# A change to a kernel

A Trainium2 kernel in raw Bass. Each change is traced through the code before it is run; then its result is given, and at the end why.

## The inputs

From the reference program:

~~~python
D_MODEL = 1024
BATCH = 1
SEQ = 256
DEPTH = 1
DEC_BATCH = 1
DEC_SEQ = 2048
PAST_LEN = 128
N_ATTN_HEADS = 4
QK_DIM = 64
V_DIM = 2 * QK_DIM
ATTN_WIDTH = N_ATTN_HEADS * V_DIM
QK_WIDTH = N_ATTN_HEADS * 2 * QK_DIM
N_FOURIER_GROUPS = 4
FOURIER_GROUP_DIM = 128
FOURIER_WIDTH = N_FOURIER_GROUPS * FOURIER_GROUP_DIM
MIX_WIDTH = ATTN_WIDTH + FOURIER_WIDTH
IN_WIDTH = 2 * QK_WIDTH + ATTN_WIDTH + FOURIER_WIDTH
D_FF = -(-8 * D_MODEL // (3 * 256)) * 256
ROPE_THETA = 10000.0
Q_BLOCK = 128
LN_EPS = 1e-5
ALPHA = (2 * DEPTH) ** 0.25
BETA = (8 * DEPTH) ** -0.25
N_MOD = 6
kernel_name = 'hymba_fnet_diffattn_deepnorm_encoder'
_drawn_inputs = setup_inputs
def setup_inputs(seed: int = 0) -> dict:
    key = jax.random.key(seed)
    ks = jax.random.split(key, 24)
    nrm = lambda k, shape, s: jax.random.normal(k, shape, jnp.float32) * s
    w_in = nrm(ks[4], (DEPTH, D_MODEL, IN_WIDTH), D_MODEL ** -0.5)
    v_scale = jnp.concatenate([jnp.ones((2 * QK_WIDTH,), jnp.float32),
                               jnp.full((ATTN_WIDTH,), BETA, jnp.float32),
                               jnp.ones((FOURIER_WIDTH,), jnp.float32)])
    w_in = w_in * v_scale
    return {
        'x_prompt': nrm(ks[0], (BATCH, SEQ, D_MODEL), 1.0),
        'x_sample': nrm(ks[1], (DEC_BATCH, DEC_SEQ, D_MODEL), 1.0),
        'c_prompt': nrm(ks[2], (BATCH, D_MODEL), 1.0),
        'c_sample': nrm(ks[3], (DEC_BATCH, D_MODEL), 1.0),
        'w_ada': nrm(ks[5], (DEPTH, D_MODEL, N_MOD * D_MODEL), 0.1 * D_MODEL ** -0.5),
        'b_ada': nrm(ks[6], (DEPTH, N_MOD * D_MODEL), 0.01),
        'w_in': w_in,
        'lambda_q1': nrm(ks[7], (DEPTH, QK_DIM), 0.1),
        'lambda_k1': nrm(ks[8], (DEPTH, QK_DIM), 0.1),
        'lambda_q2': nrm(ks[9], (DEPTH, QK_DIM), 0.1),
        'lambda_k2': nrm(ks[10], (DEPTH, QK_DIM), 0.1),
        'subln_g': 1.0 + nrm(ks[11], (DEPTH, V_DIM), 0.02),
        'w_fourier': nrm(ks[12], (DEPTH, N_FOURIER_GROUPS, FOURIER_GROUP_DIM, FOURIER_GROUP_DIM), FOURIER_GROUP_DIM ** -0.5),
        'w_out': nrm(ks[13], (DEPTH, MIX_WIDTH, D_MODEL), BETA * MIX_WIDTH ** -0.5),
        'ln1_g': 1.0 + nrm(ks[14], (DEPTH, D_MODEL), 0.02),
        'ln1_b': nrm(ks[15], (DEPTH, D_MODEL), 0.02),
        'w_gate': nrm(ks[16], (DEPTH, D_MODEL, D_FF), BETA * D_MODEL ** -0.5),
        'w_up': nrm(ks[17], (DEPTH, D_MODEL, D_FF), BETA * D_MODEL ** -0.5),
        'w_down': nrm(ks[18], (DEPTH, D_FF, D_MODEL), BETA * D_FF ** -0.5),
        'ln2_g': 1.0 + nrm(ks[19], (DEPTH, D_MODEL), 0.02),
        'ln2_b': nrm(ks[20], (DEPTH, D_MODEL), 0.02),
    }
def setup_inputs(seed=0):
    import zlib
    import numpy as np
    out = dict(_drawn_inputs(seed))
    spreads = {}
    factors = {'lambda_q1': 31.712,
     'lambda_k1': 49.64,
     'lambda_q2': 24.467,
     'lambda_k2': 38.392,
     'subln_g': 61.69,
     'ln1_g': 23.651,
     'ln1_b': 23.459,
     'ln2_g': 23.545,
     'ln2_b': 24.214,
     'w_gate': 4.852,
     'w_up': 4.733,
     'w_down': 4.731}
    for name, (base, spread) in spreads.items():
        noise = np.random.default_rng([zlib.crc32(name.encode()), seed]).standard_normal(out[name].shape)
        drawn = base * np.exp(spread * noise) if base else spread * noise
        out[name] = __import__('jax').numpy.asarray(drawn.astype(out[name].dtype))
    for name, factor in factors.items():
        out[name] = (out[name] * factor).astype(out[name].dtype)
    return out
~~~

## The kernel

This version passes the check below. Parts that the changes do not touch are left out, as marked.

~~~python
from contextlib import ExitStack
import math
import concourse.bass as bass
from concourse import mybir
F32 = mybir.dt.float32
F32R = mybir.dt.float32r
ALU = mybir.AluOpType
ACT = mybir.ActivationFunctionType
AX_X = mybir.AxisListType.X
P = 128
D = 1024
KD = D // P
PROMPT, SAMPLE = 256, 2048
PT, ST = PROMPT // P, SAMPLE // P
NT = PT + ST
HEADS, QK, MAPS = 4, 64, 2
# ... lines 17 to 20 left out
FT = FF // P
# ... lines 22 to 25 left out
BLOCK_TILES = 6
# ... lines 27 to 36 left out
    def sem(self, name):
        self.sems.append(self.nc.alloc_semaphore(f"{self.tag}_{name}"))
        return self.sems[-1]
# ... lines 40 to 65 left out
def w_in_piece(n):
    return n % KD, slice(n // KD * 512, (n // KD + 1) * 512)
LATER = (SH2 * D, SC2 * D, G1 * D, G2 * D)
def project(nc, keep, x, cT, w_ada, b_ada, lam_in, mod_rows, w_in, w_hi, rope, qs_d, ks_d, v_d, up_d, fold_d, b0_d, mid_d, q_landed, k_first, stored):
    with ExitStack() as ctx:
# ... lines 71 to 75 left out
        h_hi, h_lo = s.sb("h_hi", [P, 2, KD, P], F32R), s.sb("h_lo", [P, 2, KD, P], F32R)
# ... lines 77 to 103 left out
        cols = qk_tp[:, 0, 0, 0:4 * KD].rearrange("p (n r) -> p n r", r=2)
# ... lines 105 to 114 left out
        h_done, hhi_done, hlo_done = s.sem("h_done"), s.sem("hhi_done"), s.sem("hlo_done")
# ... lines 116 to 130 left out
        ORDER = list(range(PT, NT)) + list(range(PT))
# ... lines 132 to 141 left out
        def _(sp):
            def load_ada(u):
# ... lines 144 to 148 left out
                rows = slice(u % 2 * (D // 2), (u % 2 + 1) * (D // 2))
# ... lines 150 to 156 left out
            def load_attention():
                sp.wait_ge(qk_stored, 64 * ST)
                sp.wait_ge(chunk_done[0], NT)
                for i in range(4):
                    for part in range(2):
                        at = 4 * (i // 2) + i % 2 * 2
                        keys = slice(PROMPT + i % 2 * D, PROMPT + (i % 2 + 1) * D)
# ... lines 164 to 167 left out
            def store_qk(t):
                sp.wait_ge(qklo_done, t + 1)
                cols = slice(ORDER[t] * P, (ORDER[t] + 1) * P)
                for n, dram in ((0, qs_d), (1, ks_d)):
                    for part, tile in ((0, qk_hi), (1, qk_lo)):
                        sp.dma_start(dram[:, part].rearrange("h m c t -> (m c) h t")[:, :, cols],
# ... lines 174 to 187 left out
            def piece(n):
                if n >= NARROW + 8:
                    sp.wait_ge(w_lo_done, n - 7)
                elif n >= NARROW + 4:
                    sp.wait_ge(ada_w_used, KD)
                elif n >= 4:
                    sp.wait_ge(w_lo_done, n - 3)
                k, at = w_in_piece(n)
                place, landed, _ = raw_piece(n)
                sp.dma_start(place, w_in[k * P:(k + 1) * P, at]).then_inc(landed, 16)
# ... lines 198 to 253 left out
        def _(act):
            def split_h(t):
                act.wait_ge(h_done, t + 1)
                if t >= 2:
                    act.wait_ge(chunk_done[3], t - 1)
                nc.scalar.activation(h_hi[:, t % 2, :, :], h_raw[:], ACT.Copy).then_inc(hhi_done, 1)
# ... lines 260 to 264 left out
            def split_w(n):
                k, at = w_in_piece(n)
                place, landed, use = raw_piece(n)
                act.wait_ge(landed, 16 * use)
                nc.scalar.activation(w_hi[:, k, at], place, ACT.Copy).then_inc(w_hi_done, 1)
# ... lines 270 to 274 left out
            nc.scalar.activation(h_hi[:, 0, 0:KD // 2, :], h_raw[:, 0:KD // 2, :], ACT.Copy).then_inc(hhi_half, 1)
            act.wait_ge(h_done, 1)
            nc.scalar.activation(h_hi[:, 0, KD // 2:, :], h_raw[:, KD // 2:, :], ACT.Copy).then_inc(hhi_done, 1)
            for n in range(10, SPLIT_AHEAD):
                split_w(n)
            for t in range(NT):
                if t + 1 < NT:
                    split_h(t + 1)
# ... lines 283 to 297 left out
        def _(pool):
# ... lines 299 to 301 left out
            def split_l(t):
                pool.wait_ge(hhi_done, t + 1)
                if t >= 2:
                    pool.wait_ge(chunk_done[3], t - 1)
                nc.gpsimd.tensor_tensor(h_lo[:, t % 2, :, :], h_raw[:], h_hi[:, t % 2, :, :].bitcast(F32),
                                        ALU.subtract).then_inc(hlo_done, 1)
            def differences(k):
# ... lines 309 to 313 left out
                nc.gpsimd.tensor_tensor(pair[:, 1::2, :], u[:, 0::2, :], u[:, 1::2, :], ALU.subtract).then_inc(minus_done, 1)
            def fold_odd(k):
                pool.wait_ge(minus_done, k + 1)
                pool.wait_ge(plus_done, k + 1)
                nc.gpsimd.tensor_tensor(u[:, 2, :], pair[:, 1, :], pair[:, 3, :], ALU.subtract)
# ... lines 319 to 332 left out
            nc.gpsimd.tensor_tensor(h_lo[:, 0, 0:KD // 2, :], h_raw[:, 0:KD // 2, :], h_hi[:, 0, 0:KD // 2, :].bitcast(F32),
                                    ALU.subtract).then_inc(hlo_half, 1)
            pool.wait_ge(hhi_done, 1)
            nc.gpsimd.tensor_tensor(h_lo[:, 0, KD // 2:, :], h_raw[:, KD // 2:, :], h_hi[:, 0, KD // 2:, :].bitcast(F32),
                                    ALU.subtract).then_inc(hlo_done, 1)
# ... lines 338 to 352 left out
        def _(pe):
# ... lines 354 to 362 left out
            def products(c, k, slot):
                cols = slice(c * 512, (c + 1) * 512)
                nc.tensor.matmul(acc[:, c, :], h_hi[:, slot, k, :], w_hi[:, k, cols], start=(k == 0), stop=False)
                nc.tensor.matmul(acc[:, c, :], h_hi[:, slot, k, :], w_lo[:, k, cols], start=False, stop=False)
                return nc.tensor.matmul(acc[:, c, :], h_lo[:, slot, k, :], w_hi[:, k, cols], start=False,
# ... lines 368 to 402 left out
            for n in range(2 * KD):
                m = nc.tensor.transpose(cols[:, n, :], rows[:, n * P:(n + 1) * P], keep["ident"][0:2, 0:2])
            m.then_inc(cols_done, 1)
            pe.wait_ge(hlo_half, 1)
            for t in range(NT):
# ... lines 408 to 411 left out
                for c in range(4):
                    if t and c < 2:
                        pe.wait_ge(turned_done, 2 * t + c - 1)
                    elif t:
# ... lines 416 to 436 left out
        def _(dve):
            half = QK // 2
            def norm(t):
# ... lines 440 to 448 left out
                nc.vector.tensor_scalar(x_in[:, slot, :], x_in[:, slot, :], mv[:, slot, 0:1], mv[:, slot, 3:4],
                                        ALU.subtract, ALU.mult).then_inc(xn_done, 1)
# ... lines 451 to 461 left out
            def rotate(t, c):
# ... lines 463 to 466 left out
                src = acc[:, c, :].rearrange("p (m d) -> p m d", d=QK)
# ... lines 468 to 471 left out
                nc.vector.tensor_tensor(direct, src, table(0, 0, QK), ALU.mult)
                nc.vector.tensor_tensor(cross[:, :, 0:half], src[:, :, half:QK], table(1, 0, half), ALU.mult)
                nc.vector.tensor_tensor(cross[:, :, half:QK], src[:, :, 0:half], table(1, half, QK),
                                        ALU.mult).then_inc(turned_done, 1)
            def split_qk(t):
                dve.wait_ge(qkhi_done, t + 1)
                nc.vector.tensor_tensor(qk_lo[:], qk_tp[:], qk_hi[:].bitcast(F32), ALU.subtract).then_inc(qklo_done, 1)
            def fold_even(k):
# ... lines 480 to 486 left out
                nc.vector.tensor_tensor(u[:, 1, :], pair[:, 0, :], pair[:, 2, :], ALU.subtract).then_inc(even_done, 1)
# ... lines 488 to 502 left out
            def take_sums(n):
                dve.wait_ge(sums_done, n + 1)
                at = slice(4 * (n % 2), 4 * (n % 2) + 4)
# ... lines 506 to 510 left out
            def split_w(n):
                k, at = w_in_piece(n)
                dve.wait_ge(w_hi_done, n + 1)
                nc.vector.tensor_tensor(w_lo[:, k, at], raw_piece(n)[0], w_hi[:, k, at].bitcast(F32),
                                        ALU.subtract).then_inc(w_lo_done, 1)
# ... lines 516 to 523 left out
            def take_cols():
                dve.wait_ge(cols_done, 1)
                for n in range(2):
                    nc.vector.tensor_scalar(keep["mod"][:, n * KD:(n + 1) * KD, :], cols[:, n * KD:(n + 1) * KD, :],
# ... lines 528 to 537 left out
            nc.vector.tensor_tensor(lam_s[:, 4:5], lam_s[:, 3:4], lam_s[:, 2:3], ALU.subtract)
# ... lines 539 to 613 left out
def ring_order():
    place = {}
    for N in range(LAST_STEP):
        C = N - 2
        for g in range(4):
            for m in quads_with(turned_in, N) if g == 1 else ():
                place["y", m] = len(place)
            for m in quads_with(lambda m: turned_in(m) + 2, N) if g == 3 else ():
                place["z", m] = len(place)
            if 0 <= C < STEPS and g < w_items(C):
                place[C, g] = len(place)
    return place
# ... lines 626 to 629 left out
def load_queries(sp, w_hi, qs_d, m, landed):
    head, pair = divmod(m, ST // 2)
    cols = slice(PROMPT + pair * 2 * P, PROMPT + (pair + 1) * 2 * P)
    for form in range(2):
        for part in range(2):
            rows = slice((part ^ form) * QK, (part ^ form) * QK + QK)
            i = 4 * (m % 2) + 2 * form
            sp.dma_start(w_hi[rows, i:i + MAPS, 512:768].bitcast(F32),
                         qs_d[head, part].rearrange("m c t -> c m t")[:, :, cols]).then_inc(landed[m % 2], 16)
def attention(nc, keep, w_hi, q_landed, k_first, left, qs_d, ks_d, v_d, att_d, ahead, up_d, tab_p, w_f, chan):
    with ExitStack() as ctx:
        s = Scope(nc, ctx, "att")
        SC = QK ** -0.5
        HALF = ST // 2 * P
        place = ring_order()
# ... lines 645 to 702 left out
        def _(sp):
# ... lines 704 to 718 left out
            def load_prompt():
                sp.wait_ge(s_done, half_place(ST * 3, 0, 0))
                for part in range(2):
                    for form in range(2):
                        rows = slice((part ^ form) * QK, (part ^ form) * QK + QK)
# ... lines 724 to 731 left out
            for part in range(2):
                rows = slice(part * QK, (part + 1) * QK)
                for mp in range(MAPS):
                    sp.dma_start(k_p[rows, mp].bitcast(F32), ks_d[:, part, mp].rearrange("h c t -> c h t")[:, :, 0:PROMPT]).then_inc(p_landed, 16)
            for N in range(LAST_STEP + 1):
# ... lines 737 to 753 left out
                for m in quads_with(lambda m: turned_in(m) + 3, N):
                    sp.wait_ge(*split_of(m))
                    for part, tile in ((0, f_hi), (1, f_lo)):
                        src = tile[:, m % 2, :].bitcast(F32)
                        if is_prompt(last_of(m)):
                            i = 2 * (last_of(m) - SAMPLE_STEPS)
                            sp.dma_start(att_d[part, i:i + 2].rearrange("h c t -> c h t")[:, :, 0:PROMPT],
                                         src.rearrange("p (h t) -> p h t", h=2)).then_inc(stored[m % 2], 16)
                        else:
                            head, quarter = divmod(m, ST // 4)
                            cols = slice(PROMPT + quarter * 512, PROMPT + (quarter + 1) * 512)
                            sp.dma_start(att_d[part, head][:, cols], src).then_inc(stored[m % 2], 16)
# ... lines 766 to 769 left out
        def _(pe):
            def scores(N, mp, h):
# ... lines 772 to 774 left out
                if is_prompt(N):
                    if N == SAMPLE_STEPS and mp == 0:
                        pe.wait_ge(p_landed, 16 * 12)
                    for i in range(2):
                        head = 2 * (N - SAMPLE_STEPS) + i
                        for t in range(PT):
                            tokens = slice(t * P, (t + 1) * P)
# ... lines 782 to 784 left out
                else:
# ... lines 786 to 792 left out
                    tokens = slice(N % 2 * P, (N % 2 + 1) * P)
# ... lines 794 to 799 left out
            def turn(key, tiles):
                if place[key]:
                    pe.wait_ge(ring_read, place[key])
# ... lines 803 to 811 left out
            def sum_values(m, chunk):
                if chunk == 0:
                    N = last_of(m)
                    pe.wait_ge(ring_read, place[N, w_items(N) - 1] + 1)
# ... lines 816 to 819 left out
                    elif m % (ST // 4) == 0:
                        head = m // (ST // 4)
                        pe.wait_ge(v_landed[head % 2], 16 * (head // 2 + 1))
                if is_prompt(last_of(m)):
                    i, t = divmod(chunk, PT)
# ... lines 825 to 851 left out
        def _(act):
            def take(key):
                act.wait_ge(ring_full, place[key] + 1)
            def store_weights(C, item):
# ... lines 856 to 859 left out
                if is_prompt(C):
                    dst = w_p[:, m % 2, 2 * item:2 * item + 2, :].rearrange("p k (t q) -> p t k q", t=PT)
                    src = ring[:].rearrange("p (t k) q -> p t k q", t=PT)
                else:
                    dst = w[:, m % 2, 4 * item:4 * item + 4, C % 4 * P:(C % 4 + 1) * P]
                    src = ring[:]
                nc.scalar.activation(dst, src, ACT.Copy).then_inc(ring_read, 1)
            def exponential(N, mp, h):
# ... lines 868 to 873 left out
                if is_prompt(N):
                    act.wait_ge(bound_done, quad_of(N) - 1)
                    for i in range(4):
                        cols = slice(i * PROMPT, (i + 1) * PROMPT)
                        m = nc.scalar.activation(e[:, cols], sc[:, x % 3, cols], ACT.Exp, bias=bias[:, i:i + 1], scale=SC,
# ... lines 879 to 883 left out
            for N in range(LAST_STEP):
                C = N - 2
                for g in range(4):
                    for m in quads_with(turned_in, N) if g == 0 else ():
                        act.wait_ge(sum_done, m + 1)
                        if m >= 2:
                            act.wait_ge(ring_full, place["y", m - 2] + 1)
# ... lines 891 to 907 left out
        def _(pool):
# ... lines 909 to 920 left out
            def squares(m):
                pool.wait_ge(ring_read, place["y", m] + 1)
# ... lines 923 to 925 left out
            def rescale(m):
# ... lines 927 to 932 left out
                if m >= 2:
                    pool.wait_ge(ring_full, place["z", m - 2] + 1)
                nc.gpsimd.tensor_tensor(z[:, slot], y[:, slot], rstd[:, slot].unsqueeze(2).to_broadcast([P, 4, P]),
                                        ALU.mult).then_inc(zs_done, 1)
            def split_out(m):
                pool.wait_ge(ring_read, place["z", m] + 1)
# ... lines 939 to 942 left out
                nc.gpsimd.tensor_tensor(f_lo[:, m % 2, :], f_raw[:, m % 2, :], f_hi[:, m % 2, :].bitcast(F32),
                                        ALU.subtract).then_inc(flo_done, 1)
# ... lines 945 to 956 left out
        def _(dve):
# ... lines 958 to 994 left out
            def weigh(B, half):
                if is_prompt(B):
                    parts = [(slice(i * PROMPT, (i + 1) * PROMPT), i) for i in (2 * half, 2 * half + 1)]
                else:
                    parts = [(slice(half * HALF, (half + 1) * HALF), 0)]
                for cols, i in parts:
                    m = nc.vector.scalar_tensor_tensor(e0[:, B % 3, cols], e1[:, B % 2, cols], ratio[:, B % 2, i:i + 1],
                                                       e0[:, B % 3, cols], ALU.mult, ALU.add)
                m.then_inc((w_done, w2_done)[half], 1)
            def variance(m):
                slot = m % 2
                if is_late(m):
                    dve.wait_ge(ring_read, place["y", m] + 1)
# ... lines 1008 to 1020 left out
            def split_out(m):
                dve.wait_ge(ring_read, place["z", m] + 1)
# ... lines 1023 to 1025 left out
                nc.vector.tensor_tensor(f_lo[:, m % 2, :], f_raw[:, m % 2, :], f_hi[:, m % 2, :].bitcast(F32),
                                        ALU.subtract).then_inc(flo_late, 1)
# ... lines 1028 to 1052 left out
OPERANDS = 7
H_B11, H_T2, H_T3, H_B21, H_T4, H_T1, H_B22 = range(OPERANDS)
CHUNKS = PT + 4 * 4
PROMPT_SET = -1
def chunk_place(i):
    return (PROMPT_SET, i) if i < PT else divmod(i - PT, 4)
# ... lines 1059 to 1062 left out
def fourier_to_end(nc, keep, ahead, x, fold_d, b0_d, mid_d, up_d, tab_p, tab_s, signs, att_d, w_out, mod_rows, ln1_g, ln1_b, x1_d, h7_d,
                   total_d, w_gu, w_dn, ln2_g, ln2_b, y):
    with ExitStack() as ctx:
# ... lines 1066 to 1112 left out
        signs_done = s.sem("signs_done")
        chan_done, chi_done, clo_done = s.sem("chan_done"), s.sem("chi_done"), s.sem("clo_done")
        b0hi_done, b0lo_done = s.sem("b0hi_done"), s.sem("b0lo_done")
        chunk_used, shi_done, slo_done = s.sem("chunk_used"), s.sem("shi_done"), s.sem("slo_done")
        mid_summed, midhi_done, midlo_done = s.sem("mid_summed"), s.sem("midhi_done"), s.sem("midlo_done")
        mid_mixed, mid_out = s.sem("mid_mixed"), s.sem("mid_out")
        mixed, fp_done, direct_done, combined = s.sem("mixed"), s.sem("fp_done"), s.sem("direct_done"), s.sem("combined")
        row1_landed = s.sem("row1_landed")
        m_landed = [s.sem("m_landed0"), s.sem("m_landed1")]
# ... lines 1122 to 1127 stand in the diff
        x1_stored = [s.sem("x1_stored0"), s.sem("x1_stored1")]
        h2_stored = [s.sem("h2_stored0"), s.sem("h2_stored1")]
        tsum_done, tsum_stored = s.sem("tsum_done"), s.sem("tsum_stored")
        BLOCKS, TILES, PARTS = NT // BLOCK_TILES, BLOCK_TILES, FT // 2
        PAIRS = TILES // 2
        HALF = PAIRS * P
        BANKS = 2 * TILES
        CHUNKS7 = OPERANDS * PAIRS
        RINGS = (6, 8, 8)
        DOWN_ORDER = (0, 2, 1, 3, 4, 5)
        A_ORDER = ((0, 0), (1, 0), (1, 1), (0, 1))
        w_hi, w_lo = cut(0, 512, "j", j=OPERANDS), cut(3584, 512, "j", j=OPERANDS)
        dn_hi, dn_lo = cut(7168, D, "i", i=2), cut(9216, D, "i", i=2)
        h_hi, h_lo = ([cut(first if j == 0 else rest + (j - 1) * 4 * HALF, HALF, "k", k=4) for j in range(OPERANDS)]
# ... lines 1142 to 1161 left out
        hhi_done, hlo_pool, hlo_dve = s.sem("hhi_done"), s.sem("hlo_pool"), s.sem("hlo_dve")
# ... lines 1163 to 1175 left out
        def parts(step, first=0):
            for G in range(first, BLOCKS * PARTS):
                step(G // PARTS, G % PARTS, G)
        def dn(m):
            return bank[:, (6, 7, 0, 1)[m % 4], :]
        def place_of(F):
            return "io" if F % (2 * PARTS) == 2 else "raw"
# ... lines 1183 to 1186 left out
        def raw_ready(F):
            sem = {"io": io_landed, "raw": raw_landed}[place_of(F)]
            return sem, 32 * sum(place_of(f) == place_of(F) for f in range(F + 1))
# ... lines 1190 to 1194 left out
        def closes(part):
            return part == PARTS - 1
        def is_last(b, part):
            return b == BLOCKS - 1 and closes(part)
        def norms_late(b, part):
            return b > 0 and 2 <= part < 2 + TILES
        def late_place(b, part):
            return TILES * (b - 1) + part - 2
        LAST = NT - TILES
        def last_gate(n, half):
            return gate2[:, half * 512:(half + 1) * 512] if n < TILES - PT else (both, less)[half]
        def gated_dn(n):
# ... lines 1207 to 1212 stand in the diff
                return spare[:, i - 4, :]
            return (io if i < 4 else dn_raw)[:, i % 4 // 2, i % 2 * 512:(i % 2 + 1) * 512]
        def h_ready(b, c):
            i = c % RINGS[b]
            before = sum(len(range(i, CHUNKS7, RINGS[e])) for e in range(b) if i < RINGS[e])
            return h_landed[i], 16 * (before + c // RINGS[b] + 1)
        def f_of(t):
            if t < PT:
                return f_p[:, :, t * P:(t + 1) * P]
            k, quarter = divmod(t - PT, 4)
            return f_all[:, k, :, quarter, :]
        @block.sync
        def _(sp):
# ... lines 1226 to 1237 left out
            def load_m(r):
                if r >= 2:
                    sp.wait_ge(acc_done, r - 1)
# ... lines 1241 to 1250 left out
            def store_operand(t, j, src, done):
                pos = (t - PT) % NT
                dst = h7_d[pos // BLOCK_TILES, j, pos % BLOCK_TILES // 2].rearrange("p (k q) -> p k q", q=P)
                sp.dma_start(dst, src).then_inc(done, 16)
# ... lines 1255 to 1264 left out
            def store_sums(t):
                sp.wait_ge(tsum_done, t // 2 + 1)
                for j, src in ((H_T2, t2), (H_T3, t3), (H_T1, t1), (H_T4, t4)):
                    store_operand(t, j, src, tsum_stored)
            def operands_stored(t):
                sp.wait_ge(h2_stored[0], 32 * (t // 2))
                sp.wait_ge(h2_stored[1], 16 * (t // 2))
                sp.wait_ge(tsum_stored, 64 * (t // 2))
            def weights(F):
                G, which = divmod(F, 2)
                before = [f for f in range(F) if place_of(f) == "raw"]
                if F == 0:
                    sp.wait_ge(mlo_done, PT + 8)
# ... lines 1278 to 1293 stand in the diff
                    sp.dma_start(dn_raw[:, i, :], w_dn.rearrange("t p (i c) -> t i p c", i=2)[part][i]).then_inc(dnraw_landed[i], 16)
# ... lines 1295 to 1305 stand in the diff
                elif c == 4 and b == 0:
                    sp.wait_ge(mlo_done, NT)
                elif c == 0 and b > 1:
                    sp.wait_ge(late_stored, 16 * TILES * (b - 1))
                elif c == 4 and b:
                    sp.wait_ge(dnlo_done, 2 * PARTS * b)
                sp.dma_start(h_in(b, c), h7_d[b, j, q]).then_inc(h_ready(b, c)[0], 16)
            def store_total(b, pos):
                j = DOWN_ORDER[pos]
                sp.wait_ge(added, BANKS * (PARTS * (b + 1) - 1) + 2 * pos + 2)
# ... lines 1316 to 1330 left out
            def finish(n):
                j = DOWN_ORDER[n]
                for half in range(2):
                    cols = slice(half * 512, (half + 1) * 512)
                    sp.wait_ge(y_done, LAST + 2 * n + half + 1)
                    sp.dma_start(y[FFN_ORDER[LAST + j]][:, cols], total[:, j, cols]).then_inc(y_stored, 16)
# ... lines 1337 to 1358 left out
            for r in range(NT - 1):
# ... lines 1360 to 1368 left out
                if r == 15:
                    operands_stored(PT + TILES)
                    for c in range(4):
                        hidden(0, c // PAIRS, c % PAIRS)
# ... lines 1373 to 1379 left out
            for c in range(6, CHUNKS7):
                hidden(0, c // PAIRS, c % PAIRS)
# ... lines 1382 to 1400 left out
            def step(b, part, G):
# ... lines 1402 to 1419 left out
                if closes(part) and not is_last(b, part):
                    for c in range(CHUNKS7):
                        hidden(b + 1, c // PAIRS, c % PAIRS)
# ... lines 1423 to 1432 left out
            sp.wait_ge(wlo_done, OPERANDS * 2 * PARTS * BLOCKS)
# ... lines 1434 to 1442 left out
        def _(act):
# ... lines 1444 to 1469 left out
            def split_m(t):
                if t < PT:
                    act.wait_ge(chunk_used, PT + 1)
                else:
                    act.wait_ge(combined, 2)
                    act.wait_ge(acc_done, t - 1)
# ... lines 1476 to 1505 left out
            def split_w(F, j):
# ... lines 1507 to 1509 left out
                    act.wait_ge(wsum_done, 2 * F + 1)
                if j == 6:
                    act.wait_ge(wsum_done, 2 * F + 2)
                if F:
                    act.wait_ge(prod_done, OPERANDS * (F - 1) + j + 1)
                else:
                    act.wait_ge(mixed, GROUPS * 5)
                nc.scalar.activation(w_hi[:, j, :], operand(F, j), ACT.Copy).then_inc(whi_done, 1)
# ... lines 1518 to 1525 stand in the diff
                    nc.scalar.activation(h_hi[j][:, :, q * P:(q + 1) * P], src, ACT.Copy).then_inc(hhi_done, 1)
            def split_down(G, i):
                act.wait_ge(dnraw_landed[i], 16 * (G + 1))
                if G:
                    act.wait_ge(dn_done, BANKS * G)
                nc.scalar.activation(dn_hi[:, i, :], dn_raw[:, i, :], ACT.Copy).then_inc(dnhi_done, 1)
            def copy_first(F, dst):
                act.wait_ge(prod_done, OPERANDS * F + 1)
# ... lines 1534 to 1578 left out
            split_m(1)
            split_sums(3)
            for t in range(1, NT - 1):
                if t + 1 < NT:
                    split_m(t + 1)
                for j in {14: (0, 1, 2, 3), 15: (4, 5, 6)}.get(t, ()):
                    split_w(0, j)
                if t == NT - 2:
                    split_h(0, 0)
# ... lines 1588 to 1595 stand in the diff
            split_h(0, 3)
            split_h(0, 4)
            modulate(NT - 3)
            moments1(NT - 2)
            split_h(0, 5)
            normalise1(NT - 2)
            split_h(0, 6)
            def step(b, part, G):
                F = 2 * G
# ... lines 1605 to 1610 left out
                if part == 0:
                    for j in range(OPERANDS):
# ... lines 1613 to 1636 left out
                for j in range(OPERANDS):
                    if j == 2 and refills:
                        split_h(b + 1, 0)
# ... lines 1640 to 1650 left out
                if refills:
                    for j in range(1, OPERANDS):
                        if j == 5:
                            first_of_gate(G + 1)
                        split_h(b + 1, j)
# ... lines 1656 to 1672 left out
        def _(pool):
            def split_table(i):
                pool.wait_ge(tabhi_done, i + 1)
                nc.gpsimd.tensor_tensor(tab_lo[:, i % 2, :], tab_raw[i % 3], tab_hi[:, i % 2, :].bitcast(F32),
                                        ALU.subtract).then_inc(tablo_done, 1)
            def split_wo(k):
                pool.wait_ge(wo_hi_done, k + 1)
                nc.gpsimd.tensor_tensor(wo_lo[:, k, :], wo_raw[:, k % 2, :], wo_hi[:, k, :].bitcast(F32),
                                        ALU.subtract).then_inc(wo_lo_done, 1)
            def split_m(t):
                pool.wait_ge(mhi_done, t + 1)
                nc.gpsimd.tensor_tensor(m_lo[:, t % 2, HEADS:, :], f_of(t), m_hi[:, t % 2, HEADS:, :].bitcast(F32),
                                        ALU.subtract).then_inc(mlo_done, 1)
# ... lines 1686 to 1697 left out
            def scale_and_shift(t):
                slot = t % 2
                if t == 0:
                    pool.wait_ge(row1_landed, 64)
                pool.wait_ge(normed1, t + 1)
                if t >= 2:
                    pool.wait_ge(x1_stored[slot], 16 * (t // 2))
                    pool.wait_ge(n2_done, t - 1)
                nc.gpsimd.tensor_tensor(x1[:, slot, :], res[slot], norm1_g, ALU.mult)
                pool.drain()
                nc.gpsimd.tensor_tensor(x1[:, slot, :], x1[:, slot, :], norm1_b, ALU.add).then_inc(x1_done, 1)
            def split_w(F, j):
# ... lines 1710 to 1716 stand in the diff
                    cols = slice(q * P, (q + 1) * P)
                    nc.gpsimd.tensor_tensor(h_lo[j][:, :, cols], src, h_hi[j][:, :, cols].bitcast(F32), ALU.subtract).then_inc(hlo_pool, 1)
            def split_a(G, n):
                i, c = A_ORDER[n]
                pool.wait_ge(ahi_done, 4 * G + n + 1)
                nc.gpsimd.tensor_tensor(a_lo[:, i, c, :], sil[:, i, c, :], a_hi[:, i, c, :].bitcast(F32), ALU.subtract).then_inc(alo_done, 1)
            def rstd(N, at):
                pool.wait_ge(var_done, N + 1)
                nc.gpsimd.tensor_tensor(at[:, 3:4], at[:, 2:3], keep["minus_half"][:], ALU.pow)
                pool.drain()
                nc.gpsimd.tensor_tensor(at[:, 5:6], at[:, 4:5], at[:, 3:4], ALU.mult).then_inc(rstd_done, 1)
            def gate_sums(G, n):
# ... lines 1729 to 1731 left out
                for half in range(2) if n >= TILES - PT else (None,):
                    cols = slice(0, D) if half is None else slice(half * 512, (half + 1) * 512)
                    tile = total[:, DOWN_ORDER[n], cols]
# ... lines 1735 to 1748 left out
            for t in range(NT - 1):
# ... lines 1750 to 1753 left out
                if t == NT - 2:
                    split_h(0, 0)
# ... lines 1756 to 1758 left out
                if t < NT - 2:
                    scale_and_shift(t)
            split_h(0, 1)
            split_h(0, 2)
            rstd1(NT - 1)
            split_h(0, 3)
            split_h(0, 4)
            rstd2(NT - 2)
            split_h(0, 5)
            split_h(0, 6)
            def step(b, part, G):
                F = 2 * G
                refills = closes(part) and not is_last(b, part)
                if norms_late(b, part - 1):
# ... lines 1773 to 1780 stand in the diff
                if refills:
                    for j in range(3):
                        split_w(F + 2, j)
                    split_a(G, 0)
                    split_a(G, 1)
                    split_w(F + 2, 3)
                    split_h(b + 1, 0)
                    split_a(G, 2)
# ... lines 1789 to 1791 left out
                    for j in range(1, OPERANDS):
                        split_h(b + 1, j)
                elif is_last(b, part):
# ... lines 1795 to 1798 left out
                else:
                    for j in range(OPERANDS):
# ... lines 1801 to 1820 left out
        def _(pe):
            def sums(i):
# ... lines 1823 to 1835 left out
                for g in range(GROUPS):
                    if part == 0 and k == 0 and g >= 2:
                        pe.wait_ge((midlo_done, mid_out)[g - 2], 1)
                    rows = slice(g * P, (g + 1) * P)
# ... lines 1840 to 1851 left out
            def channels(dst, tr, g, hi, lo, start, stop):
                rows = slice(g * P, (g + 1) * P)
# ... lines 1854 to 1856 left out
            def mix_channels(part):
                for g in range(GROUPS):
                    pe.wait_ge(slo_done, GROUPS * (part + 1) + g + 1)
                    if part == PROMPT_SET:
                        for tr in range(2):
                            cols = slice(tr * PROMPT, (tr + 1) * PROMPT)
                            m = channels(bank[:, first_bank(part) + g, 0:PROMPT], tr, g, sum_hi[:, g, cols], sum_lo[:, g, cols],
# ... lines 1864 to 1878 left out
            def products(t, half):
# ... lines 1880 to 1885 left out
                        pe.wait_ge(gated1, t - 1)
                else:
                    pe.wait_ge(mlo_done, t + 1)
                for k in range(4 * half, 4 * half + 4):
                    if t == 0:
                        pe.wait_ge(wo_lo_done, k + 1)
                    for c in range(2):
                        cols = slice(c * 512, (c + 1) * 512)
                        dst = acc[:, slot, c, :]
# ... lines 1895 to 1900 stand in the diff
                pe.wait_ge(n2_done, t + 1)
                if t:
                    pe.wait_ge(h2_done, t)
                else:
                    pe.wait_ge(combined, 2)
                for k in range(KD):
                    m = nc.tensor.transpose(tp[:, k, :], x1_n[:, k * P:(k + 1) * P], keep["ident"][:])
                m.then_inc(tp_done, 1)
            for tr in range(2):
# ... lines 1910 to 1929 left out
                if t < NT - 1:
                    turn(t - 2)
            def phase(b, part, F):
                for j in range(OPERANDS):
                    if F == 0 and j == 2:
                        pe.wait_ge(gated1, NT - 1)
                    if F == 0 and j == 3:
                        turn(NT - 3)
                    if F == 2 and j == 6:
# ... lines 1939 to 1946 stand in the diff
                    elif j > 4:
                        pe.wait_ge(bank_read[bank], 2 * F + 1)
                    elif F:
                        pe.wait_ge(bank_read[bank], F if bank in (0, 3) else 2 * F)
                    dst = gu[:, bank, 0:HALF]
                    for k in range(4):
                        cols = slice(k * P, (k + 1) * P)
                        nc.tensor.matmul(dst, w_hi[:, j, cols], h_hi[j][:, k, :], start=(k == 0), stop=False)
                        nc.tensor.matmul(dst, w_hi[:, j, cols], h_lo[j][:, k, :], start=False, stop=False)
                        m = nc.tensor.matmul(dst, w_lo[:, j, cols], h_hi[j][:, k, :], start=False, stop=(k == 3))
                    m.then_inc(prod_done, 1)
            def down(G):
                pe.wait_ge(dnlo_done, 2 * G + 2)
                for m_ in range(BANKS):
                    pos, half = divmod(m_, 2)
                    q, c = divmod(DOWN_ORDER[pos], 2)
# ... lines 1963 to 1973 left out
                    tokens = slice(q * P, (q + 1) * P)
                    for i in range(2):
                        cols = slice(half * 512, (half + 1) * 512)
                        nc.tensor.matmul(dst, a_hi[:, i, c, tokens], dn_hi[:, i, cols], start=(i == 0), stop=False)
                        nc.tensor.matmul(dst, a_hi[:, i, c, tokens], dn_lo[:, i, cols], start=False, stop=False)
                        m = nc.tensor.matmul(dst, a_lo[:, i, c, tokens], dn_hi[:, i, cols], start=False, stop=(i == 1))
# ... lines 1980 to 1991 left out
        def _(dve):
            def split_op(i):
                dve.wait_ge(ophi_done, i + 1)
                nc.vector.tensor_tensor(op_lo[:, i % 3, :], op_raw[i % 3], op_hi[:, i % 3, :].bitcast(F32),
                                        ALU.subtract).then_inc(oplo_done, 1)
            def split_sums(part):
                for g in range(GROUPS):
                    dve.wait_ge(shi_done, GROUPS * (part + 1) + g + 1)
                    nc.vector.tensor_tensor(sum_lo[:, g, :], bank[:, first_bank(part) + g, :], sum_hi[:, g, :].bitcast(F32),
                                            ALU.subtract).then_inc(slo_done, 1)
            def combine(par):
                base = first_bank(2 * par + 1)
                dve.wait_ge(direct_done, GROUPS * (par + 1))
                for g in range(GROUPS):
# ... lines 2006 to 2010 left out
                    nc.vector.tensor_tensor(f0[:, :, par::2], near(cos), near(sin), ALU.subtract)
                    if par:
                        nc.vector.tensor_tensor(f3[:, :, 1::2], near(cos), near(sin), ALU.add)
                        far_cos, far_sin = (tile[:, 256:].rearrange("p (k c) -> p k c", k=4) for tile in (cos, sin))
                        nc.vector.tensor_tensor(f2[:, ::-1, ::-2], far_cos, far_sin, ALU.subtract)
                        m = nc.vector.tensor_tensor(f1[:, ::-1, ::-2], far_cos, far_sin, ALU.add)
                    else:
# ... lines 2018 to 2020 left out
                        nc.vector.tensor_tensor(f2[:, 3:0:-1, 126::-2], far_cos, far_sin, ALU.subtract)
                        nc.vector.tensor_tensor(f1[:, 3:0:-1, 126::-2], far_cos, far_sin, ALU.add)
                        nc.vector.tensor_tensor(f2[:, 0, 126:0:-2], cos[:, 449:], sin[:, 449:], ALU.subtract)
                        m = nc.vector.tensor_tensor(f1[:, 0, 126:0:-2], cos[:, 449:], sin[:, 449:], ALU.add)
                if par == 0:
                    quarter = bank[:, base:base + GROUPS, 256]
                    nc.vector.tensor_tensor(f_all[:, 0, :, 2, 0], direct[:, :, 256], quarter, ALU.subtract)
                    m = nc.vector.tensor_tensor(f_all[:, 0, :, 3, 0], direct[:, :, 256], quarter, ALU.add)
                m.then_inc(combined, 1)
            def variance1(slot, src):
                for i in range(2):
                    nc.vector.bn_stats(stats1[:, i, :], src[:, i * 512:(i + 1) * 512])
# ... lines 2033 to 2036 left out
            def operands(t):
# ... lines 2038 to 2043 left out
                nc.vector.tensor_tensor(t1, b12, b11, ALU.subtract)
                nc.vector.tensor_tensor(t3, b22, b12, ALU.subtract)
                dve.drain()
                nc.vector.tensor_tensor(t2, b22, t1, ALU.subtract)
                dve.drain()
                nc.vector.tensor_tensor(t4, b21, t2, ALU.subtract).then_inc(tsum_done, 1)
            def residual1(t):
# ... lines 2051 to 2053 left out
                dve.wait_ge(acc_done, t + 1)
# ... lines 2055 to 2063 left out
            def normalise1(t):
                dve.wait_ge(rstd1_done, t + 1)
                nc.vector.tensor_scalar(res[t % 2], res[t % 2], mv1[:, 0, t % 2, 0:1], mv1[:, 0, t % 2, 3:4],
                                        ALU.subtract, ALU.mult).then_inc(normed1, 1)
            def scale_and_shift(t):
                slot = t % 2
                dve.wait_ge(x1_stored[slot], 16 * (t // 2))
                dve.wait_ge(n2_done, t - 1)
                nc.vector.tensor_tensor(x1[:, slot, :], res[slot], norm1_g, ALU.mult)
                dve.drain()
                nc.vector.tensor_tensor(x1[:, slot, :], x1[:, slot, :], norm1_b, ALU.add).then_inc(x1_done, 1)
            def sums_w(F):
                dve.wait_ge(*raw_ready(F))
                if F:
                    dve.wait_ge(wlo_done, OPERANDS * F)
                both, less = sums_of(F)
                nc.vector.tensor_tensor(both, raw_block(F, 1, 0), raw_block(F, 1, 1), ALU.add)
                dve.drain()
                nc.vector.tensor_tensor(raw_block(F, 1, 0), raw_block(F, 0, 0), raw_block(F, 1, 0), ALU.subtract)
                nc.vector.tensor_tensor(less, both, raw_block(F, 0, 0), ALU.subtract).then_inc(wsum_done, 1)
            def last_sum_w(F):
                less = sums_of(F)[1]
# ... lines 2086 to 2096 stand in the diff
            def take(F, j, first, dst):
                dve.wait_ge(prod_done, OPERANDS * F + j + 1)
                return nc.vector.tensor_tensor(dst, first, gu[:, j % 4, 0:HALF], ALU.add)
            def take_u(F, c):
                dve.wait_ge(x_done, F + 1)
                take(F, 1, c[:, 0, 0, :], c[:, 0, 1, :]).then_inc(bank_read[1], 1)
                dve.drain()
            def take_v(F, c):
                take(F, 2, c[:, 0, 1, :], c[:, 1, 1, :]).then_inc(bank_read[2], 1)
# ... lines 2106 to 2140 left out
            def gate_last(n):
                G = PARTS * BLOCKS - 1
                if n == 0:
                    dve.wait_ge(wlo_done, OPERANDS * 2 * PARTS * BLOCKS)
# ... lines 2145 to 2189 left out
            for i in range(CHUNKS):
                split_op(i)
                if i == 0:
                    for tr in range(2):
                        dve.wait_ge(chi_done, tr + 1)
                        nc.vector.tensor_tensor(chan_lo[:, tr, :], bank[:, 4 + tr, :], chan_hi[:, tr, :].bitcast(F32),
                                                ALU.subtract).then_inc(clo_done, 1)
                if i == 1:
                    dve.wait_ge(b0hi_done, 1)
                    nc.vector.tensor_tensor(b0_lo, b0_raw, b0_hi.bitcast(F32), ALU.subtract).then_inc(b0lo_done, 1)
                    dve.wait_ge(midhi_done, 1)
                    nc.vector.tensor_tensor(mid_lo[:], bank[:, 6, 0:2 * GROUPS].rearrange("p (g c) -> p g c", c=2),
                                            mid_hi[:].bitcast(F32), ALU.subtract).then_inc(midlo_done, 1)
# ... lines 2203 to 2223 left out
            split_h(0, 0)
            normalise1(NT - 2)
            operands(NT - 6)
            split_h(0, 1)
            split_h(0, 2)
            residual1(NT - 1)
            scale_and_shift(NT - 2)
            def step(b, part, G):
# ... lines 2232 to 2246 left out
                def beside_up(m):
                    if refills and m in (1, 3, 5, 7):
                        split_h(b + 1, m // 2 + 1)
# ... lines 2250 to 2252 left out
                if opens:
                    split_h(b, 5 if b else 3)
                take_v(F, sil)
                if opens and b:
                    split_h(b, 6)
                    sums_w(F + 1)
                if G == 0:
                    normalise1(NT - 1)
                    split_h(0, 4)
# ... lines 2262 to 2265 left out
                take_c11(F, sil)
                if G == 0:
                    split_h(0, 5)
                    split_h(0, 6)
                take_c21(F, sil)
                take_c22(F, sil)
                if not (opens and b):
                    sums_w(F + 1)
# ... lines 2274 to 2279 stand in the diff
                if is_last(b, part):
                    residual(2)
                elif G:
                    sums_w(F + 2)
                if G:
                    split_down(G, 0)
                take_v(F + 1, up)
                if closes(part):
# ... lines 2288 to 2304 left out
                if refills:
                    split_h(b + 1, 0)
# ... lines 2307 to 2320 left out
def layer(nc, a):
# ... lines 2322 to 2333 left out
    h7_d = scratch("scr_h7_d", [NT // BLOCK_TILES, OPERANDS, BLOCK_TILES // 2, P, 512])
# ... lines 2335 to 2418 left out
~~~

## The check

Each version is built for the chip and then run in the instruction-level simulator with its race detector on. The run must end, and the outputs must be finite and agree with the reference within bounds. A version can fail by a data race, a semaphore race, a deadlock, NaN or inf, wrong values, a read of memory that it has not written, or a refusal by the build. The simulator fills memory that was never written with NaN and refuses most reads of bytes that still belong to an earlier tile. The race detector takes semaphore waits and drains, with what follows from them, as order. Queue order serves between TensorE's matmuls and transposes, except in the row-tile case below; on another engine it does not order a compute instruction's write after an earlier compute instruction's read, whatever the distance. It also counts as data races, when nothing orders them, two engines on one PSUM bank and 32-partition quadrant, reads included; two matmuls from different row tiles of one tiling mode into one bank and quadrant; and two Pool instructions in which different Q7 cores both read or both write the same 16 partitions, the cores being counted from each operand's start partition. A wait on an engine's compute instruction covers its earlier compute instructions. Most reads of SBUF or PSUM bytes last written under another tensor's name are refused, padding included.

## Change 1, to the kernel above

~~~diff
--- before.py
+++ after.py
@@ -1122,6 +1122,7 @@
         x_landed = s.sem("x_landed")
         mhi_done, mlo_done = s.sem("mhi_done"), s.sem("mlo_done")
         acc_done, gated1, summed1 = s.sem("acc_done"), s.sem("gated1"), s.sem("summed1")
+        wo_used = s.sem("wo_used")
         var1_done, rstd1_done, normed1, x1_done = s.sem("var1_done"), s.sem("rstd1_done"), s.sem("normed1"), s.sem("x1_done")
         var2_done, rstd2_done, n2_done = s.sem("var2_done"), s.sem("rstd2_done"), s.sem("n2_done")
         tp_done, h2_done = s.sem("tp_done"), s.sem("h2_done")
@@ -1207,6 +1208,15 @@
             return raw[:, n % 4, :, :].rearrange("p h c -> p (h c)") if n % 4 < 2 else dn_raw[:, n % 4 - 2, :]
         def chunk_of(b, j, q):
             return CHUNKS7 * b + PAIRS * j + q
+        def on_vector(b, j):
+            return (1, 2) if b == 0 and j in (2, 4, 6) else (2,)
+        def low_half(b, j, q):
+            vector = q in on_vector(b, j)
+            n = sum((p in on_vector(e, i)) == vector for e in range(b + 1) for i in range(OPERANDS) for p in range(PAIRS)
+                    if (e, i, p) <= (b, j, q))
+            return (hlo_dve if vector else hlo_pool), n
+        def low_halves(b):
+            return [low_half(b, OPERANDS - 1, q) for q in (0, PAIRS - 1)]
         def h_in(b, c):
             i = c % RINGS[b]
             if b == 0 and i >= 4:
@@ -1278,16 +1288,16 @@
                 if place_of(F) == "raw" and before:
                     sp.wait_ge(wlo_done, OPERANDS * (before[-1] + 1))
                 if place_of(F) == "io":
-                    sp.wait_ge(hlo_pool, 2 * OPERANDS * (G // PARTS + 1))
-                    sp.wait_ge(hlo_dve, OPERANDS * (G // PARTS + 1))
+                    for done in low_halves(G // PARTS):
+                        sp.wait_ge(*done)
                 for i in range(2):
                     sp.dma_start(raw_rows(F, i), w_gu[G % PARTS, which].rearrange("p (i c) -> i p c", i=2)[i]).then_inc(raw_ready(F)[0], 16)
             def down_weights(part, G):
                 if G == 0:
                     sp.wait_ge(x1_done, NT)
                 elif part == 0:
-                    sp.wait_ge(hlo_pool, 2 * OPERANDS * (G // PARTS + 1))
-                    sp.wait_ge(hlo_dve, OPERANDS * (G // PARTS + 1))
+                    for done in low_halves(G // PARTS):
+                        sp.wait_ge(*done)
                 else:
                     sp.wait_ge(dnlo_done, 2 * G)
                 for i in range(2):
@@ -1295,11 +1305,7 @@
             def hidden(b, j, q):
                 c = PAIRS * j + q
                 if c >= RINGS[b]:
-                    before, place = divmod(c - RINGS[b], PAIRS)
-                    if place == 2:
-                        sp.wait_ge(hlo_dve, OPERANDS * b + before + 1)
-                    else:
-                        sp.wait_ge(hlo_pool, 2 * (OPERANDS * b + before) + place + 1)
+                    sp.wait_ge(*low_half(b, *divmod(c - RINGS[b], PAIRS)))
                 elif c == 0 and b == 0:
                     sp.wait_ge(mlo_done, PT + 12)
                     sp.wait_ge(wlo_done, OPERANDS)
@@ -1518,8 +1524,10 @@
             def split_h(b, j):
                 if b:
                     act.wait_ge(prod_done, OPERANDS * (2 * PARTS * b - 1) + j + 1)
+                elif j > 4:
+                    act.wait_ge(acc_done, NT)
                 elif j:
-                    act.wait_ge(acc_done, NT)
+                    act.wait_ge(wo_used, (3, 4, 6, 7)[j - 1])
                 for q in range(PAIRS):
                     act.wait_ge(*h_ready(b, PAIRS * j + q))
                     src = h_in(b, PAIRS * j + q).rearrange("p (k t) -> p k t", t=P)
@@ -1588,8 +1596,9 @@
                 elif t >= 2:
                     modulate(t - 2)
                 moments1(t - 1)
+                if t == NT - 2:
+                    split_h(0, 1)
                 normalise1(t - 1)
-            split_h(0, 1)
             split_h(0, 2)
             modulate(NT - 4)
             first_of_gate(0)
@@ -1710,7 +1719,9 @@
                 pool.wait_ge(whi_done, OPERANDS * F + j + 1)
                 nc.gpsimd.tensor_tensor(w_lo[:, j, :], operand(F, j), w_hi[:, j, :].bitcast(F32), ALU.subtract).then_inc(wlo_done, 1)
             def split_h(b, j):
-                for q in range(2):
+                for q in range(PAIRS):
+                    if q in on_vector(b, j):
+                        continue
                     r = chunk_of(b, j, q)
                     pool.wait_ge(hhi_done, r + 1)
                     src = h_in(b, PAIRS * j + q).rearrange("p (k t) -> p k t", t=P)
@@ -1773,8 +1784,6 @@
                     shift(io[:, 1, :]).then_inc(y_done, 1)
                 for j in range(OPERANDS):
                     split_w(F + 1, j)
-                if G == 0:
-                    scale_and_shift(NT - 1)
                 if norms_late(b, part):
                     rstd(late_place(b, part), mv[:, 0, :])
                     scale(late_place(b, part), io[:, 1, :])
@@ -1895,6 +1904,8 @@
                         nc.tensor.matmul(dst, m_hi[:, slot, k, :], wo_hi[:, k, cols], start=(k == 0), stop=False)
                         nc.tensor.matmul(dst, m_hi[:, slot, k, :], wo_lo[:, k, cols], start=False, stop=False)
                         m = nc.tensor.matmul(dst, m_lo[:, slot, k, :], wo_hi[:, k, cols], start=False, stop=(k == KD - 1))
+                    if t == NT - 1 and k < KD - 1:
+                        m.then_inc(wo_used, 1)
                 if half:
                     m.then_inc(acc_done, 1)
             def turn(t):
@@ -1939,8 +1950,10 @@
                         turn(NT - 1)
                     pe.wait_ge(wlo_done, OPERANDS * F + j + 1)
                     if part == 0:
-                        pe.wait_ge(hlo_pool, 2 * OPERANDS * b + 2 * j + 2)
-                        pe.wait_ge(hlo_dve, OPERANDS * b + j + 1)
+                        pe.wait_ge(*low_half(b, j, 0))
+                        if len(on_vector(b, j)) == 1:
+                            pe.wait_ge(*low_half(b, j, 1))
+                        pe.wait_ge(*low_half(b, j, 2))
                     bank = j % 4
                     if j == 4:
                         pe.wait_ge(x_done, F + 1)
@@ -2086,11 +2099,12 @@
                 dve.wait_ge(wlo_done, OPERANDS * F + 2)
                 nc.vector.tensor_tensor(less, raw_block(F, 0, 1), less, ALU.subtract).then_inc(wsum_done, 1)
             def split_h(b, j):
-                r = chunk_of(b, j, 2)
-                dve.wait_ge(hhi_done, r + 1)
-                src = h_in(b, PAIRS * j + 2).rearrange("p (k t) -> p k t", t=P)
-                cols = slice(2 * P, 3 * P)
-                nc.vector.tensor_tensor(h_lo[j][:, :, cols], src, h_hi[j][:, :, cols].bitcast(F32), ALU.subtract).then_inc(hlo_dve, 1)
+                for q in on_vector(b, j):
+                    r = chunk_of(b, j, q)
+                    dve.wait_ge(hhi_done, r + 1)
+                    src = h_in(b, PAIRS * j + q).rearrange("p (k t) -> p k t", t=P)
+                    cols = slice(q * P, (q + 1) * P)
+                    nc.vector.tensor_tensor(h_lo[j][:, :, cols], src, h_hi[j][:, :, cols].bitcast(F32), ALU.subtract).then_inc(hlo_dve, 1)
             def split_down(G, i):
                 dve.wait_ge(dnhi_done, 2 * G + i + 1)
                 nc.vector.tensor_tensor(dn_lo[:, i, :], dn_raw[:, i, :], dn_hi[:, i, :].bitcast(F32), ALU.subtract).then_inc(dnlo_done, 1)
@@ -2274,6 +2288,8 @@
                 take_c12(F, sil)
                 if opens:
                     last_sum_w(F + 1)
+                if G == 0:
+                    scale_and_shift(NT - 1)
                 if part:
                     down(b, part - 1, G - 1, beside_gate)
                 take_u(F + 1, up)
~~~

### Trace

1. The hunks in order.
   - A semaphore `wo_used`.
   - Helpers `on_vector`, `low_half` and `low_halves`.
   - The `weights`, `down_weights` and `hidden` waits go through them.
   - ScalarE `split_h`: j = 1..4 wait on `wo_used` at 3, 4, 6, 7 in place of `acc_done`.
   - ScalarE's `split_h(0, 1)` moves into trip t = 16, before `normalise1(15)`.
   - Pool `split_h` skips VectorE's chunks.
   - `scale_and_shift(17)` leaves Pool.
   - `products(17)` increments `wo_used`.
   - The PE `phase` waits change.
   - VectorE `split_h` loops over `on_vector`.
   - VectorE gains `scale_and_shift(17)` in step G = 0.

2. Counts for b = 0. `on_vector` gives (1, 2) for j = 2, 4, 6 and (2,) otherwise. Pool increments `hlo_pool` 2, 2, 1, 2, 1, 2, 1 times, 11 in all. VectorE increments `hlo_dve` 1, 1, 2, 1, 2, 1, 2 times, 10 in all; 11 + 10 = 21 = `CHUNKS7`. `low_halves(0)` gives (hlo_pool, 11) and (hlo_dve, 10). For b = 1 Pool adds 14 and VectorE 7, giving 25 and 17; for b = 2, 39 and 24. Both engines walk j upward and q upward, as the comparison `(e, i, p) <= (b, j, q)` counts. The counts agree.

3. Does `phase` still cover every chunk? At b = 0, j = 2 it waits Pool for q = 0 (`hlo_pool` 5) and VectorE for q = 2 (`hlo_dve` 4). Chunk q = 1 is `hlo_dve` 3, earlier on the same engine and counter, so it is covered. At j = 3 the length is 1 and q = 1 is waited for at `hlo_pool` 7. The last trip, j = 6, waits 11 and 10. Covered.

4. Ring reuse in `hidden`: c = 6 waits for chunk 0, c = 13 for chunk 7 = (2, 1), now VectorE's, c = 19 for chunk 13 = (4, 1), also VectorE's. Can VectorE's new share close a cycle? Chunk 14 already waited for (2, 2) and chunk 20 for (4, 2), both from the same VectorE `split_h` calls. Chunks 13 and 14 both belong to operand 4, chunks 19 and 20 to operand 6, so no operand gains a dependence on a later call. VectorE reaches `split_h(0, 4)` after `take_v(0)`, which needs product 2 and so only `split_h(0, 2)`, issued before the steps. `split_h(0, 5)` and `split_h(0, 6)` still follow `take_c11`. Closed on the printed order.

5. VectorE's subtract of `src` and `h_hi[j].bitcast(F32)` is the operation it already used, in SBUF, with `cols` now computed per q. Each waits `hhi_done, r + 1` with `r = chunk_of(b, j, q)`, so ScalarE has written the high half first. Pool and VectorE write disjoint 128-column pieces of `h_lo[j]`. No hazard between them.

6. The meaning of `wo_used`. In `products(17, half)` the increment stands after both c trips of one k, on the last of that k's six matmuls. Half 0 gives 1..4, half 1 gives 5..7, and k = 7 carries `acc_done` only. The Trainium skill's TensorE page says matmuls start and complete in program order, so a count of n says that `wo_hi` and `wo_lo` rows 0..n-1 are fully read.

7. Do 3, 4, 6, 7 match the overlaid bytes? Each high operand is 4 * 384 = 1536 elements, laid from `rest` by `(j - 1) * 4 * HALF`. If operand 1 starts 1024 elements into `wo_hi`, the ends are 2560, 4096, 5632 and 7168, in units of 1024 rows 3, 4, 6, 7. Operand 5 ends at 8704, past row 7, and keeps `acc_done, NT`. The four constants fit that start exactly. The `rest` value and the low-half base stand in left-out lines. The writers of `h_lo` wait on `hhi_done`, which follows ScalarE's wait; they are ordered if the low layout matches. Nothing printed contradicts it.

8. ScalarE now runs `split_h(0, 1)` before `normalise1(15)`. Could its wait need `normalise1(15)`? `wo_used` 3 comes from half 0, k = 0..2. The printed `products` has a branch with `gated1, t - 1` (16, residual 15) and an `else` with `mlo_done, t + 1`. Pool's `split_m` writes only `HEADS:`, that is k = 4..7, so half 0 needs no Pool split. `gated1` 16 is tile 15's residual, upstream of the normalisation. `turn(14)` precedes and needs nothing from tile 15's normalisation.

9. The same call also needs chunks 3, 4 and 5 landed. Chunk 3 is issued at r = 15. Chunk 4 waits `mlo_done, NT`, so Pool must have done `split_m(17)`. ScalarE's `split_m(17)` stands at the top of trip 16, ahead of the new call. Pool's trip 15 ends in `scale_and_shift(15)`, which waits `normed1` 16, produced by VectorE's `normalise1(15)`, not by the delayed one on ScalarE. If Pool, before `split_m(17)`, waited for ScalarE's delayed call, this would be a cycle: ScalarE waits for chunk 4, chunk 4 for Pool, Pool for ScalarE. If Pool calls it in trip 15 before `scale_and_shift(15)`, there is none. That call stands in left-out lines, as does the place of the chunk 4 and 5 loads against SP's store of tile 15. The printed lines do not decide it.

10. `scale_and_shift(17)` on VectorE waits `x1_stored[1]` for 16 * 8 = 128 (tiles 1, 3, ..., 15) and `n2_done` 16. It lacks a wait on `normed1`: is `res[1]` safe? `normalise1(17)` is on VectorE itself, and `sums_w(1)`, called because `not (opens and b)` holds, contains `dve.drain()` between. The two x1 operations have their own drain. Ordered.

11. Can VectorE hang there? It has already done `take_c12`, needing all seven products of F = 0. Product 3 follows `turn(15)`, which waits `n2_done` 16, so that wait is already met. All 21 chunks have been issued by then; the store of tile 15 is an SP matter independent of tile 17. PE's later turn of tile 17 waits for its norm, produced after this point, at F = 2, j = 6. VectorE's takes for F = 1 need F = 1 products, and `take_u` also ScalarE's `x_done`, so no cycle appears.

12. `x1_done`: Pool gives tiles 0..15, VectorE now 16 and 17 in queue order. SP's `x1_done, NT` still counts 18. Pool's former reads of `res[1]` and `norm1_g` vanish, and the VectorE increment covers the new ones. No mixed order is added.

13. Weighing: no certain fault is printed. The riskiest new access is ScalarE's early write of `h_hi[1]`, closed by `act.wait_ge(wo_used, (3, 4, 6, 7)[j - 1])` with in-order matmuls. The remaining doubt is the possible cycle of step 9, resting on unseen lines; a deadlock would be the failure. The forecast is a pass.

Verdict before the run: it passes the check (chance of passing: 66 in 100).

### Result

The version failed with a data race.

~~~text
RaceCondition: Single-core race (core 0)
WRITE(tail_plain) without proper synchronization with prior op READ(tail_plain) which is Pool instruction #629, but this WRITE is only synchronized with Pool instructions through #628. The current op is SDMA packets on HWDGE queue of SP (qSPDynamicHW) engines 0,1,2,3,4,5,6,7,8,9,10,11,12,13,14,15 (#738 on engine 0).
Prior Instruction I-15641 :  PL TensorTensor wait:S[tail_hhi_done]>=41 out=[dt.float32r@tail_rounded_set+28288:[[35840, 128], [384, 4], [1, 128]]] in=[dt.float32@tail_plain_set+5632:[[17408, 128], [1, 512]], dt.float32@tail_rounded_set+19072:[[35840, 128], [384, 4], [1, 128]]] op=AluOpType.subtract  update:S[tail_hlo_pool]++1
Current Instruction I-11593 :  SP DMACopy out=[dt.float32@tail_plain_set+5120:[[17408, 128], [1, 1024]]] in=[dt.float32@in_w_gu_set+525312:[[2048, 128], [1, 1024]]] queue=qSPDynamicHW mode=Copy oob_is_err=True cce_op=AluOpType.bypass single_packet=False ant_dge_precooked=True  update:S[tail_io_landed]+=16
~~~

## Trying a fix

The prior instruction waits `tail_hhi_done` >= 41, so `r` is 40: less 21 for block 0 this is chunk 19 of block 1, operand 6, q = 1. Pool #629 reads it at 5632 of `tail_plain`. The SP load writes 5120 to 6144 there after waiting only through Pool #628, the q = 0 split. Change 1's `low_halves` names q = 0 and q = 2. In block 0 chunk (6, 1) is VectorE's, so 11 and 10 are totals. In blocks 1 and 2 it is Pool's, so `low_half(b, 6, 0)` gives 24 and 38, while the totals are 25 and 39; the old count was the total. The repair must name q = 1 too. Doing so in the helper mends `weights`, and changes its other caller, `down_weights`, with it. `phase` already waits for q = 1, and `hidden` waits per chunk.

~~~diff
--- before.py
+++ after.py
@@ -1217,5 +1217,5 @@
             return (hlo_dve if vector else hlo_pool), n
         def low_halves(b):
-            return [low_half(b, OPERANDS - 1, q) for q in (0, PAIRS - 1)]
+            return [low_half(b, OPERANDS - 1, q) for q in range(PAIRS)]
         def h_in(b, c):
             i = c % RINGS[b]
~~~

With all three q named, SP waits for `hlo_pool` 11, 25, 39 and `hlo_dve` 10, 17, 24, the last low-half splits of each block on both engines. Block 0 only gains a redundant wait for `hlo_dve` 9. No cycle is added, since the older code also waited for both totals at these places. The reported race stands in block 1, so the opening evidently ran. The remaining risk is a stale count in left-out lines or a later fault hidden behind this one. Chance of passing: 90 in 100.

The patched version passed the check.

The run confirms that waiting for all three last pieces closes the race, though the patched version was not run on a chip. The patch cures the fault: the missing Pool increments, 25 and 39, are real orders before SP's writes. Its wait for `hlo_dve` 9 in block 0 adds nothing, as 10 follows it. No overlap that the change set out to gain is given up.

## Why change 1 failed

The rule comes from the message: a load may overwrite a buffer that a compute engine reads only when what orders it, here SP's wait, covers that engine's last read. Before the change, `2 * OPERANDS * (G // PARTS + 1)` was Pool's total at the end of each block, so these lines were safe at every block. The Trainium skill's architecture page calls unsynchronised access to the same memory a real hazard, so a chip could compute wrong low halves.

The trace in hindsight. The fault slipped by in step 2: its figures are right, but its "The counts agree" does not hold for `low_halves` beyond block 0. It writes "`low_halves(0)` gives (hlo_pool, 11) and (hlo_dve, 10)", then "For b = 1 Pool adds 14 and VectorE 7, giving 25 and 17". The latter are totals of what the engines do; `low_halves(1)` was never evaluated. Its value for Pool is 24, one short of the total of 25 that step 2 had found. The removed waits covered every split of block 1, which was 28 on Pool under the old division.

Step 3 checked `phase` only at b = 0, and that is PE's wait, which does not hold back SP's DMA. No step visited the replaced waits in `weights` and `down_weights` for a later block. Step 13 therefore named another access as riskiest, and its "no certain fault is printed" is false: the short count stands in the diff.

The possible cycle of step 9 did not occur: the patched version leaves those lines unchanged and passed.

To carry over. When a helper replaces a constant wait count and the division of work between engines varies by block, evaluate the helper for a block under each division and compare it with the engine's last increment in that block. The first block alone does not show that the last piece is covered.
